# A change to a kernel

A Trainium2 kernel in Tile. Each change is traced through the code before it is run; then its result is given, and at the end why.

## The inputs

From the reference program:

~~~python
D_MODEL = 1024
BATCH = 1
SEQ = 512
DEPTH = 1
HEAD_DIM = 64
N_ATT_HEADS = 12
ATT_WIDTH = N_ATT_HEADS * HEAD_DIM
DILATED_PATTERNS = ((128, 1), (512, 4), (2048, 16))
ATT_BLOCK = 128
SSM_EXPAND = 2
SSM_INNER = SSM_EXPAND * D_MODEL
SSM_HEAD_DIM = 64
SSM_HEADS = SSM_INNER // SSM_HEAD_DIM
SSM_GROUPS = 8
SSM_STATE = 128
SSM_CONV = 4
SSM_CHUNK = 128
CONV_DIM = SSM_INNER + 2 * SSM_GROUPS * SSM_STATE
FFN_HIDDEN = 4 * D_MODEL
N_BRANCHES = 2
IN_SPLITS = (ATT_WIDTH, ATT_WIDTH, ATT_WIDTH, SSM_INNER, CONV_DIM, SSM_HEADS, N_BRANCHES * D_MODEL)
IN_PROJ_WIDTH = sum(IN_SPLITS)
RMS_EPS = 1e-6
D_MIX = D_MODEL
D_CONV = D_MIX // 2
D_RET = D_MIX - D_CONV
N_RET_HEADS = 4
RET_HEAD_DIM = D_RET // N_RET_HEADS
CONV_WIDTH = 31
CHUNK = 128
D_FF = ((8 * D_MODEL // 3 + 255) // 256) * 256
D_PLE = 256
ROPE_BASE = 10000.0
EPS = 1e-6
D_IN = 2 * D_CONV + 4 * D_RET
_drawn_inputs = setup_inputs
def setup_inputs(seed=0):
    out = dict(first_inputs(seed))
    for name, value in second_inputs(seed + 1).items():
        if name != "x":
            out[name + "_2"] = value
    return out
def setup_inputs(seed=0):
    import zlib
    import numpy as np
    out = dict(_drawn_inputs(seed))
    spreads = {}
    factors = {'b_gate': 8.0,
     'mix_pre_norm_2': 6.559,
     'conv_dw_b_2': 22.25,
     'conv_ln_w_2': 46.185,
     'conv_ln_b_2': 46.036,
     'mix_post_norm_2': 33.197,
     'ffn_pre_norm_2': 41.984,
     'ffn_post_norm_2': 174.815,
     'ple_post_norm_2': 200.0}
    for name, (base, spread) in spreads.items():
        noise = np.random.default_rng([zlib.crc32(name.encode()), seed]).standard_normal(out[name].shape)
        drawn = base * np.exp(spread * noise) if base else spread * noise
        out[name] = __import__('jax').numpy.asarray(drawn.astype(out[name].dtype))
    for name, factor in factors.items():
        out[name] = (out[name] * factor).astype(out[name].dtype)
    return out
~~~

## The kernel

This version passes the check below. Parts that the changes do not touch are left out, as marked.

~~~python
from contextlib import ExitStack
from types import SimpleNamespace
import concourse.bass as bass
import concourse.tile as tile
from concourse import mybir
from concourse._compat import with_exitstack
F32 = mybir.dt.float32
F32R = mybir.dt.float32r
AF = mybir.ActivationFunctionType
ALU = mybir.AluOpType
PSUM = bass.MemoryType.PSUM
P = 128
S = 512
D = 1024
NT = S // P
# ... lines 16 to 29 left out
def constants():
# ... lines 31 to 43 left out
    mult = ((delta >= 0) & (delta <= 128)) * 1 + ((delta >= 0) & (delta <= 512) & (delta % 4 == 0)) * 1 \
# ... lines 45 to 50 left out
    cos, sin = np.cos(ang).T.astype(f), np.sin(ang).T.astype(f)
# ... lines 52 to 61 left out
def kernel_body(
    ctx: ExitStack, tc: tile.TileContext,
    x, norm_mix_pre_w, w_in, b_gate, conv_w, conv_b, dt_bias, a_log, d_skip, ssm_norm_w,
    w_att_proj, w_ssm_proj, w_out, norm_mix_post_w, norm_ffn_pre_w, w_up, w_down,
# ... lines 66 to 69 left out
):
    nc = tc.nc
    act, dve, pool, pe, dma = nc.scalar, nc.vector, nc.gpsimd, nc.tensor, nc.sync
    const = ctx.enter_context(tc.tile_pool(name="const", bufs=1))
    wp = ctx.enter_context(tc.tile_pool(name="wp", bufs=1))
    wrp = ctx.enter_context(tc.tile_pool(name="wrp", bufs=2))
    wsp = ctx.enter_context(tc.tile_pool(name="wsp", bufs=6))
    nbp = ctx.enter_context(tc.tile_pool(name="nbp", bufs=2))
    smp = ctx.enter_context(tc.tile_pool(name="smp", bufs=4))
    psp = ctx.enter_context(tc.tile_pool(name="psp", bufs=8, space=PSUM))
    def ps_tile(name):
        return psp.tile([P, 512], F32, tag="ps", name=name)
    N = SimpleNamespace(extra=None, slots=0, pools=0)
# ... lines 83 to 104 left out
    def side(gen, delay=0.0, after=None):
        t = SimpleNamespace(gen=gen, ready=state.clock + delay, done=False, after=after)
        tasks.append(t)
        return t
    def require(*ts):
        for t in ts:
            while not t.done:
                live = [q for q in tasks if q.after is None or q.after.done]
                nxt = min(live, key=lambda q: q.ready)
                state.clock = max(state.clock, nxt.ready)
                run_stage(nxt)
    def free_size(ap):
        n = 1
# ... lines 118 to 130 stand in the diff
    c0_sb = const.tile([P, 3 * P + 32 + P + 16], F32, name="c0_sb")
    ident = c0_sb[:, 0:P]
    triu = c0_sb[:, P:2 * P]
    ones = c0_sb[:, 2 * P:3 * P]
    sel = const.tile([P, 32], F32R, name="sel")
    ones_r = const.tile([P, P], F32R, name="ones_r")
# ... lines 137 to 145 left out
    def norm_vec(v, name):
        t = nbp.tile([P, D], F32, tag="nb", name=name)
        dma.dma_start(t, bcast_rows(v, D))
        return t
    def slot(name):
        N.slots += 1
        if N.extra is not None and N.slots % 8 >= 6:
            return N.extra.tile([P, 2, 1024], F32R, tag="wx", name=name)
        return wsp.tile([P, 2, 1024], F32R, tag="ws", name=name)
    lo_eng = {"e": dve}
# ... lines 156 to 161 stand in the diff
            r = load()
            lo_eng["e"] = dve
            return r
        return f
    def load_fm(pieces, nk, name):
        raw = wrp.tile([P, 2048], F32, tag="wr", name=f"{name}r")
        width = sum(n for _, n in pieces)
        rv = raw[:, :nk * width].rearrange("p (k c) -> p k c", k=nk)
        c = 0
        for src, n in pieces:
            dma.dma_start(rv[:, :, c:c + n], src.rearrange("(k p) c -> p k c", p=P))
            c += n
        slots = []
        for m in range(width // P):
            s = slot(f"{name}s{m}")
            v = s[:, :, :nk * P].rearrange("p h (k c) -> p h k c", k=nk)
            split_weights(v[:, 0], v[:, 1], rv[:, :, m * P:(m + 1) * P])
            slots.append(v)
        return slots
    def load_tm(pieces, nk, per, name):
        raw = wrp.tile([P, 2048], F32, tag="wr", name=f"{name}r")
        width = sum(n for _, n in pieces)
        rv = raw[:, :nk * width].rearrange("p (k c) -> p k c", k=nk)
        c = 0
        for src, n in pieces:
            dma.dma_start(rv[:, :, c:c + n], src.rearrange("(k p) c -> p k c", p=P))
            c += n
        res = []
        for k in range(0, nk, per):
            m = min(per, nk - k)
            s = slot(f"{name}s{k}")
            v = s[:, :, :m * width].rearrange("p h (k c) -> p h k c", k=m)
            split_weights(v[:, 0], v[:, 1], rv[:, k:k + m, :])
            for j in range(m):
                res.append((v[:, 0, j, :], v[:, 1, j, :]))
        return res
    def fm_mm(ps, w, xf, ks, first=True, last=True, n0=0, n1=S):
        n = len(ks)
        for i, (kw, kx) in enumerate(ks):
            hi, lo = xf(kx, 0)[:, n0:n1], xf(kx, 1)[:, n0:n1]
            mm(ps[:, n0:n1], lhsT=w[:, 0, kw, :], rhs=hi, start=first and i == 0, stop=False)
# ... lines 203 to 216 stand in the diff
        dve.tensor_sub(dst[:, 1], src, dst[:, 0])
    units = []
    def unit(load, compute):
        units.append((load, compute))
    def step(fn):
        units.append((None, lambda _: fn()))
    AHEAD = 2
    def run_units():
        pend = []
        nxt = far = 0
        for i in range(len(units)):
# ... lines 228 to 233 left out
            while nxt <= min(far, len(units) - 1):
                pend.append(units[nxt][0]() if units[nxt][0] else None)
# ... lines 236 to 239 left out
    def rstd_of(parts, name):
        v = smp.tile([P, 1], F32, tag="ms", name=f"{name}v")
        if len(parts) == 2:
            dve.tensor_scalar(v, parts[0], parts[1], EPS, op0=ALU.add, op1=ALU.add)
        else:
            dve.tensor_scalar(v, parts[0], 1.0, EPS, op0=ALU.mult, op1=ALU.add)
# ... lines 246 to 248 left out
    def square_sum(src, junk, name):
        ss = smp.tile([P, 1], F32, tag="ss", name=f"{name}ss", bufs=8)
        act.activation(junk, src, AF.Square, scale=1.0 / 32.0, accum_out=ss)
        return ss
    def to_fm(src, u, t, name):
        for hf in range(2):
            ps = ps_tile(f"{name}{hf}")
            pv = ps.rearrange("p (k c) -> p k c", k=4)
            for k in range(4):
                tr(pv[:, k, :], src[:, (hf * 4 + k) * P:(hf * 4 + k + 1) * P], ident)
            sl = slice(hf * 4, hf * 4 + 4)
            act.copy(u[:, 0, sl, t * P:(t + 1) * P], pv)
            dve.tensor_sub(u[:, 1, sl, t * P:(t + 1) * P], pv, u[:, 0, sl, t * P:(t + 1) * P])
    def u_acc(u):
        return lambda k, hl: u[:, hl, k, :]
    up = ctx.enter_context(tc.tile_pool(name="up", bufs=1))
    spill = ctx.enter_context(tc.tile_pool(name="spill", bufs=1, space=bass.MemoryType.DRAM))
# ... lines 266 to 268 left out
    def next_u(name):
        return up.tile([P, 2, KD, S], F32R, tag="U", name=name)
    def pools(stack, *specs):
        for name, bufs, *rest in specs:
            kw = {"side": rest[0]} if rest else {}
            N.pools += 1
            setattr(N, name, stack.enter_context(tc.tile_pool(name=f"{name}_{N.pools}", bufs=bufs, **kw)))
    def ld(w, c, n, r0=0, nk=8, name=""):
        return lambda: load_fm([(w[r0:r0 + nk * P, c:c + n], n)], nk, name)
# ... lines 278 to 280 left out
    U = next_u("U1")
    XU = u_acc(U)
    u_ready = {}
# ... lines 284 to 327 left out
    x0p = x0s.enter_context(tc.tile_pool(name="x0", bufs=4, side="right"))
# ... lines 329 to 335 left out
    def first_norm(t):
        xn = x0p.tile([P, D], F32, tag="xn", name=f"xn_{t}", bufs=2)
        junk = x0p.tile([P, D], F32, tag="xj", name=f"xj_{t}", bufs=1)
        def gen():
# ... lines 340 to 344 left out
            if t == 0:
# ... lines 346 to 348 left out
                for h in range(2):
# ... lines 350 to 353 left out
                    sl = slice(4 * h, 4 * h + 4)
# ... lines 355 to 391 left out
        act.activation(e, ax, AF.Exp, scale=-1.0)
        dve.tensor_scalar(u1, e, 1.0, None, op0=ALU.add)
        act.activation(lu, u1, AF.Ln)
        act.activation(rr, lu, AF.Exp, scale=-1.0)
# ... lines 396 to 405 left out
        ps = ps_tile("dtps")
# ... lines 407 to 422 left out
    def v_first():
        def raw(name, rows, cols):
            r = wrp.tile([P, 2048], F32, tag="wr", name=f"{name}r")
            rv = r.rearrange("p (k c) -> p k c", k=4)
# ... lines 427 to 443 left out
        for j, (k0, nk) in enumerate(((0, 3), (3, 3), (6, 2))):
            r = x0p.tile([P, 864], F32, tag="wr1", name=f"wv2{j}r", bufs=3)
            rv = r[:, :nk * 288].rearrange("p (k c) -> p k c", k=nk)
# ... lines 447 to 452 left out
        pss = [ps_tile(f"v0_{t}") for t in range(NT)]
# ... lines 454 to 461 left out
        for j, rv in enumerate(rv1):
            nk = rv.shape[1]
# ... lines 464 to 477 left out
    def v_compute1(ws):
        for t in range(NT):
            ps = ps_tile(f"v1_{t}")
            tm_mm(ps[:, 0:288], ws, XU, t)
            act.copy(vT[:, t, 512:768], ps[:, 0:256])
            dve.tensor_copy(dtraw[:, t, :], ps[:, 256:288])
        v_end()
        held["dt"] = side(dt_math())
    w_v1 = v_first()
    unit(lambda: w_v1, v_compute1)
    AO = []
    slopes = alibi()
    OFF = [0, 128, 384, 768]
    def attention(qs, kk, kl, pr):
        ps_of = {}
        scs = []
        for e in range(2):
            h = 2 * pr + e
            G = scp.tile([P, 896], F32, tag="G", name=f"G{h}", bufs=1)
            dve.scalar_tensor_tensor(G, c1_sb[:, 0:896], -slopes[h], c1_sb[:, 896:1792], op0=ALU.mult, op1=ALU.add)
            sc = scp.tile([P, 1280], F32, tag=f"sc{e}", name=f"sc{h}", bufs=1)
            scs.append(sc)
            mx = smp.tile([P, NT], F32, tag="mx", name=f"mx{h}")
            ls = smp.tile([P, NT], F32, tag="ls", name=f"ls{h}")
            b0, b1, b2_ = (ps_tile(f"S{h}_{i}") for i in range(3))
            views = [b1[:, 384:512], b0[:, 0:256], b1[:, 0:384], b2_]
            for i in (1, 2, 0, 3):
                w = (i + 1) * P
                mm(views[i], lhsT=qs[e][:, i * P:(i + 1) * P], rhs=kk[e][:, 0:w], start=True, stop=False)
                mm(views[i], lhsT=qs[e][:, i * P:(i + 1) * P], rhs=kl[e][:, 0:w], start=False, stop=True)
            for i in (1, 2, 0, 3):
                w = (i + 1) * P
                dve.tensor_tensor_reduce(
                    out=sc[:, OFF[i]:OFF[i] + w], in0=views[i], in1=G[:, 384 - i * P:512], scale=0.125,
                    scalar=-3e38, op0=ALU.add, op1=ALU.max, accum_out=mx[:, i:i + 1])
            dve.tensor_scalar(mx, mx, -1.0, None, op0=ALU.mult)
            for i in range(NT):
                w = (i + 1) * P
                sl = sc[:, OFF[i]:OFF[i] + w]
                act.activation(sl, sl, AF.Exp, bias=mx[:, i:i + 1], accum_out=ls[:, i:i + 1])
            dve.reciprocal(ls, ls)
            for i in range(NT):
                w = (i + 1) * P
                sl = sc[:, OFF[i]:OFF[i] + w]
                dve.tensor_scalar(sl, sl, ls[:, i:i + 1], None, op0=ALU.mult)
            yield L_ATT[e]
        PTs = []
        for e in range(2):
            h = 2 * pr + e
            sc = scs[e]
            banks = [ps_tile(f"pt{h}_{b}") for b in range(3)]
            where = {0: (banks[0], 0), 1: (banks[1], 0), 2: (banks[2], 0), 3: (banks[1], 384)}
# ... lines 530 to 535 left out
            act.copy(PT[:, 0:512], banks[0])
            dve.tensor_copy(PT[:, 512:1024], banks[1])
            act.copy(PT[:, 1024:1280], banks[2][:, 0:256])
            PTs.append({0: PT[:, 0:512], 1: PT[:, 512:896], 2: PT[:, 1024:1280], 3: PT[:, 896:1024]})
            yield L_ATT[2 + e]
        po = ps_tile(f"o{pr}")
        for j in range(NT):
            for e in range(2):
                h = 2 * pr + e
                mm(po[64 * e:64 * e + 64, j * P:S], lhsT=vT[:, j, h * 64:(h + 1) * 64], rhs=PTs[e][j],
                   start=(j == 0), stop=(j == NT - 1))
        ao = N.aop.tile([P, 2, S], F32R, tag="ao", name=f"ao{pr}")
        split_fm(ao, po)
        AO.append(ao)
    def qk_compute(pr):
        def f(ws):
            qs = [qkp.tile([P, S], F32R, tag=f"qs{e}", name=f"qs{pr}_{e}") for e in range(2)]
            kk = [qkp.tile([P, S], F32R, tag=f"kk{e}", name=f"kk{pr}_{e}") for e in range(2)]
            kl = KL[pr % 2]
            own = [slice(0, 64), slice(64, 128)]
            ps = ps_tile(f"q{pr}")
            fm_mm(ps, ws[0], XU, KK8)
            for e in range(2):
                act.copy(qs[e][own[e]], ps[own[e]])
                dve.tensor_sub(qs[e][own[1 - e]], ps[own[e]], qs[e][own[e]])
            ps = ps_tile(f"k{pr}")
            fm_mm(ps, ws[1], XU, KK8)
            for e in range(2):
                act.copy(kk[e][own[e]], ps[own[e]])
                act.copy(kk[e][own[1 - e]], ps[own[e]])
                dve.tensor_sub(kl[e][own[e]], ps[own[e]], kk[e][own[e]])
            held["att", pr] = side(attention(qs, kk, kl, pr), 3.0, held.get(("att", pr - 1)))
        return f
    for pr in range(6):
        unit(ld2((wi[:, Q0 + pr * P:Q0 + (pr + 1) * P], P), (wi[:, K0 + pr * P:K0 + (pr + 1) * P], P), f"wqk{pr}"),
             qk_compute(pr))
    gt = {}
    def gate_compute(kind, i):
        def f(ws):
            for m in range(2):
                ps = ps_tile(f"g{kind}{i}_{m}")
                fm_mm(ps, ws[m], XU, KK8)
                blk = kind * 8 + 2 * i + m
                if kind == 0:
                    t = N.gap.tile([P, S], F32, name=f"gt{blk}")
                else:
                    t = N.gp.tile([P, S], F32, tag="cv", name=f"gt{blk}")
                act.activation(t, ps, AF.Sigmoid, bias=b_gateT[:, blk:blk + 1])
                if kind == 0:
                    gt[blk] = t
                else:
                    dma.dma_start(gs_dram[2 * i + m], t)
        return f
    def att_proj(i):
        def f(ws):
            require(*[held["att", pr] for pr in range(6)])
            for m in range(2):
                ps = ps_tile(f"ap{i}_{m}")
                fm_mm(ps, ws[m], lambda k, hl: AO[k][:, hl, :], [(k, k) for k in range(6)])
                t = gt[2 * i + m]
                dve.tensor_mul(t, ps, t)
                dma.dma_start(att_dram[2 * i + m], t)
        return f
    for i in range(4):
# ... lines 600 to 605 stand in the diff
        require(held["dt"])
        att.close()
        pools(ssd, ("yp", 8), ("accp", 1))
        N.ssm_acc = N.accp.tile([P, KD, S], F32, name="ssm_acc")
        pools(grp, ("gp", 2), ("g1", 1))
    step(open_ssd)
    Y = {}
    def conv_block(ps, blk, dst, name):
        acc = N.gp.tile([P, S], F32, tag="cv", name=f"cv{name}")
        act.activation(acc, ps, AF.Identity, scale=convT[:, 96 + blk:97 + blk], bias=conv_bT[:, blk:blk + 1])
        for j in range(1, 4):
            dve.scalar_tensor_tensor(acc[:, j:], ps[:, :S - j], convT[:, (3 - j) * 32 + blk:(3 - j) * 32 + blk + 1],
                                     acc[:, j:], op0=ALU.mult, op1=ALU.add)
        act.activation(dst, acc, AF.Silu)
    def ssd_group(g, xF, Bf, Cf, zs):
        gp, g1 = N.gp, N.g1
        hs = slice(4 * g, 4 * g + 4)
        xd = g1.tile([P, NT, 256], F32, tag="xd", name=f"xd{g}")
        xdd = g1.tile([P, 3, 256], F32, tag="xdd", name=f"xdd{g}")
        for cc in range(2):
            ps = ps_tile(f"xT{g}_{cc}")
# ... lines 627 to 630 left out
            p4 = ps.rearrange("p (c h q) -> p c h q", c=2, h=4)
            n = [P, 2, 4, 64]
            dve.tensor_tensor(xd[:, 2 * cc:2 * cc + 2].rearrange("p c (h q) -> p c h q", h=4), p4,
                              dt_sb[:, 2 * cc:2 * cc + 2, hs].unsqueeze(3).to_broadcast(n), op=ALU.mult)
            m = 2 - cc
            dve.tensor_tensor(xdd[:, 2 * cc:2 * cc + m].rearrange("p c (h q) -> p c h q", h=4), p4[:, 0:m],
                              wd[:, 2 * cc:2 * cc + m, hs].unsqueeze(3).to_broadcast([P, m, 4, 64]), op=ALU.mult)
# ... lines 638 to 641 left out
        act.copy(BT, pb[:, 0:384])
        pc = ps_tile(f"cb{g}")
        for c in range(NT):
            sl = slice(c * P, (c + 1) * P)
            mm(pc[:, sl], lhsT=Bf[:, sl], rhs=Cf[:, sl], start=True, stop=True)
        cbm = g1.tile([P, NT, P], F32, tag="cbm", name=f"cbm{g}")
        dve.tensor_tensor(cbm, pc.rearrange("p (c l) -> p c l", c=NT), triu.unsqueeze(1).to_broadcast([P, NT, P]),
                          op=ALU.mult)
        def decays(b):
            Ms, Cs = [], []
            for e in range(2):
                h = 4 * g + 2 * b + e
                pr_ = ps_tile(f"R{h}")
                mm(pr_, lhsT=sel[:, h:h + 1].to_broadcast([P, P]), rhs=A2, start=True, stop=True)
                dec = gp.tile([P, NT, P], F32, tag="dec", name=f"dec{h}")
                for c in range(NT):
                    act.activation(dec[:, c, :], pr_[:, c * P:(c + 1) * P], AF.Relu, scale=-1.0, bias=acs[:, c, h:h + 1])
                act.activation(dec, dec, AF.Exp, scale=-1.0)
# ... lines 660 to 664 left out
                Ms.append(M)
                Cs.append(Cp)
# ... lines 667 to 672 left out
        for c in range(3):
            mm(st[c], lhsT=BT[:, c * P:(c + 1) * P], rhs=xdd[:, c, :], start=True, stop=True)
        pv = g1.tile([P, 3, 4, 64], F32, tag="pv", name=f"pv{g}")
        n = [P, 4, 64]
        act.copy(pv[:, 0], st[0].rearrange("p (h q) -> p h q", h=4))
        for c in (1, 2):
            dve.tensor_tensor(pv[:, c], pv[:, c - 1], etot[:, c, hs].unsqueeze(2).to_broadcast(n), op=ALU.mult)
# ... lines 680 to 682 left out
        for b in range(2):
            Ms, Cs = nxt
            py = ps_tile(f"y{g}_{b}")
            for c in range(NT):
                for e in range(2):
                    hh = 2 * b + e
                    mm(py[64 * e:64 * e + 64, c * P:(c + 1) * P], lhsT=xd[:, c, hh * 64:(hh + 1) * 64],
                       rhs=Ms[e][:, c, :], start=True, stop=(c == 0))
                if c:
                    for e in range(2):
                        hh = 2 * b + e
                        mm(py[64 * e:64 * e + 64, c * P:(c + 1) * P], lhsT=pv[:, c - 1, hh, :],
# ... lines 695 to 699 left out
            dve.scalar_tensor_tensor(yb, xF[:, b, :], dskip[:, blk:blk + 1], py, op0=ALU.mult, op1=ALU.add)
            dve.tensor_mul(yb, yb, zs[:, b, :])
            ys.append(yb)
            yield L_SSD[2] if b == 0 else 0.0
        sq = [gp.tile([P, S], F32, tag=f"sq{b}", name=f"sq{g}_{b}", bufs=1) for b in range(2)]
        for b in range(2):
            act.activation(sq[b], ys[b], AF.Square)
# ... lines 707 to 709 left out
        split_fm(sr, sq[0])
        yield L_SSD[3]
        pn = ps_tile(f"gn{g}")
        mm(pn, lhsT=ones_r, rhs=sr[:, 0], start=True, stop=False)
        mm(pn, lhsT=ones_r, rhs=sr[:, 1], start=False, stop=True)
        rst = sq[1]
        act.activation(rst, pn, AF.Ln, scale=1.0 / 256.0, bias=eps_c[:, 0:1])
        act.activation(rst, rst, AF.Exp, scale=-0.5)
        for b in range(2):
            blk = 2 * g + b
            dve.scalar_tensor_tensor(ys[b], ys[b], ssm_wT[:, blk:blk + 1], rst, op0=ALU.mult, op1=ALU.mult)
            split_fm(yt[b], ys[b])
# ... lines 722 to 727 stand in the diff
                fm_mm(ps, ws[b], XU, KK8)
                conv_block(ps, 2 * g + b, xF[:, b, :], f"x{g}{b}")
            held["x"] = xF
# ... lines 731 to 736 stand in the diff
                fm_mm(ps, ws[j], XU, KK8)
                conv_block(ps, 16 + 8 * j + g, t, f"{nm}{g}")
                held[nm] = t
# ... lines 740 to 745 stand in the diff
                fm_mm(ps, ws[b], XU, KK8)
                act.activation(zs[:, b, :], ps, AF.Silu)
            held["ssd", g] = side(ssd_group(g, held["x"], held["B"], held["C"], zs), 0.0, held.get(("ssd", g - 1)))
# ... lines 749 to 754 stand in the diff
                fm_mm(ps, ws[m], lambda k, hl: Y[k][:, hl, :], KK8)
                act.copy(N.ssm_acc[:, 2 * i + m, :], ps)
        return f
    def gs_unit(i):
        unit(ld(wi, G0 + 1024 + 256 * i, 256, name=f"wgs{i}"), gate_compute(1, i))
    for g in range(GROUPS):
        unit(ld(wi, XBC0 + 256 * g, 256, name=f"wx{g}"), x_compute(g))
        unit(ld2((wi[:, B0 + g * P:B0 + (g + 1) * P], P), (wi[:, C0 + g * P:C0 + (g + 1) * P], P), f"wbc{g}"),
             bc_compute(g))
        if g == 4:
            gs_unit(0)
            for i in range(4):
                unit(ld(w_ssm_proj[0], 256 * i, 256, name=f"wsa{i}"), half_proj(i))
        unit(ld(wi, Z0 + 256 * g, 256, name=f"wz{g}"), z_compute(g))
    for i in range(1, 4):
        gs_unit(i)
    gts, outs, mxs, nts = ExitStack(), ExitStack(), ExitStack(), ExitStack()
    def open_mix():
        require(*[held["ssd", g] for g in range(4, 8)])
        grp.close()
        pools(outs, ("extra", 2, "right"))
        N.slots = 0
        pools(mxs, ("mixp", 8, "right"))
        pools(gts, ("gtp", 2))
    step(open_mix)
    MIX = []
    def ssm_proj(i):
        def f(ws):
            for m in range(2):
                b = 2 * i + m
                ga = N.gtp.tile([P, S], F32, tag="ga", name=f"ga{b}")
                dma.dma_start(ga, att_dram[b])
                gs = N.gtp.tile([P, S], F32, tag="gs", name=f"gs{b}")
                dma.dma_start(gs, gs_dram[b])
                ps = ps_tile(f"sq{b}")
                fm_mm(ps, ws[m], lambda k, hl: Y[8 + k][:, hl, :], KK8)
                acc = N.ssm_acc[:, b, :]
                dve.tensor_add(acc, ps, acc)
                dve.tensor_mul(acc, acc, gs)
                dve.tensor_add(acc, acc, ga)
                mx = N.mixp.tile([P, 2, S], F32R, tag="mix", name=f"mix{b}")
                split_fm(mx, acc)
                MIX.append(mx)
        return f
    for i in range(4):
        unit(ld(w_ssm_proj[0], 256 * i, 256, r0=1024, name=f"wsb{i}"), ssm_proj(i))
    H = []
    def open_out():
        gts.close()
        ssd.close()
        ph1.close()
        hp = ctx.enter_context(tc.tile_pool(name="hp", bufs=1))
        for t in range(NT):
            H.append(hp.tile([P, D], F32, name=f"h{t}"))
            dma.dma_start(H[t], x_v[t])
        pools(nts, ("ntp", 2), ("op", 1))
        N.wpost, N.wpre = norm_vec(norm_mix_post_w, "wpost1"), norm_vec(norm_ffn_pre_w, "wpre1")
        N.U = next_u("U2")
    step(open_out)
    def load_half(w, r0, nk, half, name):
        def f():
            r = []
            for k in range(0, nk, 4):
                m = min(4, nk - k)
                rows = w[r0 + k * P:r0 + (k + m) * P]
                r += load_tm([(rows[:, half * 512:(half + 1) * 512], 512)], m, 2, f"{name}_{half}_{k}")
            return r
        return f
    def finish(t, o, ss, wpre, u, name):
        r = rstd_of(ss, f"{name}p{t}")
        dve.scalar_tensor_tensor(H[t], o, r[:, 0:1], H[t], op0=ALU.mult, op1=ALU.add)
        src = H[t]
        if wpre is not None:
            s2 = square_sum(H[t], o, f"{name}q{t}")
            r = rstd_of([s2], f"{name}q{t}")
            dve.scalar_tensor_tensor(o, H[t], r[:, 0:1], wpre, op0=ALU.mult, op1=ALU.mult)
            src = o
        yield LAT_PRE if wpre is not None else LAT_RES
        to_fm(src, u, t, f"{name}f{t}")
    def evac_tm(o, ss, ps, t, half, first, last, name):
        if t not in o:
            o[t] = N.op.tile([P, D], F32, tag=f"o{t}", name=f"{name}o{t}")
        hs = slice(half * 512, (half + 1) * 512)
        sl = o[t][:, hs]
        if last:
            junk = N.ntp.tile([P, 512], F32, tag="junk", name=f"{name}j{half}{t}")
        if first and last:
            ss[t, half] = square_sum(ps, junk, f"{name}{half}{t}")
            dve.tensor_mul(sl, ps, N.wpost[:, hs])
        elif first:
            act.copy(sl, ps)
        else:
            dve.tensor_add(sl, ps, sl)
            if last:
                ss[t, half] = square_sum(sl, junk, f"{name}{half}{t}")
                dve.tensor_mul(sl, sl, N.wpost[:, hs])
    LAT_PRE, LAT_RES = 8.5, 6.0
    TILE_ORDER = ((0, 0), (0, 1), (1, 0), (1, 1), (0, 2), (0, 3), (1, 2), (1, 3))
    def tm_layer(w, slices, xf, key, name, between=None, drop_extra=False):
        o, ss = {}, {}
        last = len(slices) - 1
        def comp(si, half):
            k0, nk = slices[si]
            def f(ws):
                for t in range(NT):
                    ps = ps_tile(f"{name}{si}_{half}_{t}")
                    tm_mm(ps, ws, xf, t, kx0=k0)
                    evac_tm(o, ss, ps, t, half, si == 0, False, name)
            return f
        def comp_last(ws):
            k0, nk = slices[last]
            for half, t in TILE_ORDER:
                ps = ps_tile(f"{name}{last}_{half}_{t}")
                tm_mm(ps, ws[half * nk:(half + 1) * nk], xf, t, kx0=k0)
                evac_tm(o, ss, ps, t, half, last == 0, True, name)
                if half == 1:
                    u_ready[key, t] = side(finish(t, o[t], [ss[t, 0], ss[t, 1]], N.wpre, N.U, name))
        for si, (k0, nk) in enumerate(slices):
            if between is not None:
                between(si)
            loads = [load_half(w, k0 * P, nk, half, f"{name}w{si}") for half in range(2)]
            if si < last:
                for half in range(2):
                    unit(loads[half], comp(si, half))
            else:
                def load_last():
                    r = loads[0]() + loads[1]()
                    if drop_extra:
                        N.extra = None
                    return r
                unit(load_last, comp_last)
    def split_run(slots, key, name, done=None):
        xf = u_acc(N.U)
        pss = [ps_tile(f"{name}{m}") for m in range(len(slots))]
        for n0 in (0, 256):
            require(*[u_ready[key, t] for t in range(n0 // P, n0 // P + 2)])
            for m, w in enumerate(slots):
                fm_mm(pss[m], w, xf, KK8, n0=n0, n1=n0 + 256)
# ... lines 893 to 921 stand in the diff
        if si == 0:
            unit(lambda: ld(w_up[0], 0, 256, name="wup0")() + ld(w_up[0], 256, 256, name="wup1")(), up_first)
        for i in range(*n):
            unit(ld(w_up[0], 256 * i, 256, name=f"wup{i}"), up_compute(i))
        if si == 3:
            step(next_ffn)
# ... lines 928 to 944 stand in the diff
        dma.dma_start(c2_sb, c2)
        N.COS, N.SIN = c2_sb[:, 0:512], c2_sb[:, 512:1024]
        N.DECT = [c2_sb[:, 1024 + h * P:1024 + (h + 1) * P] for h in range(4)]
        N.QDEC = [c2_sb[:, 1536 + h * P:1536 + (h + 1) * P] for h in range(4)]
        N.KDEC = [c2_sb[:, 2048 + h:2049 + h] for h in range(4)]
        N.u_cv = [N.cvp.tile([P, PADC + S], F32, name=f"ucv{b}") for b in range(4)]
        for b in range(4):
            dve.memset(N.u_cv[b][:, 0:PADC], 0.0)
        N.v2 = N.cvp.tile([P, NT, 512], F32, name="v2")
        N.pt = nbp.tile([P, D], F32, tag="nb", name="pt")
        dma.dma_start(N.pt.rearrange("p (t d) -> p t d", t=NT), p_2[0, 0].rearrange("(t p) d -> p t d", p=P))
# ... lines 956 to 961 left out
    def conv_taps():
# ... lines 963 to 968 left out
        for b in range(4):
# ... lines 970 to 972 left out
            act.activation(ps, u_cv[b][:, PADC:], AF.Identity, scale=wcol(PADC, b), bias=dw_bT[:, b:b + 1])
# ... lines 974 to 976 left out
            for k in range(n_dve):
                dve.scalar_tensor_tensor(ps, u_cv[b][:, k:k + S], wcol(k, b), ps, op0=ALU.mult, op1=ALU.add)
                if (k + 1) * NPT // n_dve > done:
                    kp = n_dve + done
                    if done == 0:
                        act.activation(accp, u_cv[b][:, kp:kp + S], AF.Identity, scale=wcol(kp, b))
                    else:
                        prod = temp("prod", f"prod{b}_{kp}")
                        act.activation(prod, u_cv[b][:, kp:kp + S], AF.Identity, scale=wcol(kp, b))
                        pool.tensor_add(accp, accp, prod)
# ... lines 987 to 992 left out
            elif b > 1:
                dve.tensor_add(sm, sm, cacc[b])
        yield 2.5
        ps = ps_tile("lnmu")
        mm(ps, lhsT=ones, rhs=sm, start=True, stop=True)
        sq = [temp(tag, f"lnsq{i}") for i, tag in enumerate(("accp", "prod", "prod"))]
        for b in range(4):
            dve.scalar_tensor_tensor(cacc[b], ps, -1.0 / 512.0, cacc[b], op0=ALU.mult, op1=ALU.add)
        for b in range(3):
            act.activation(sq[b], cacc[b], AF.Square)
        dve.tensor_add(sq[0], sq[0], sq[1])
        act.activation(sq[1], cacc[3], AF.Square)
# ... lines 1005 to 1007 left out
        ps = ps_tile("lnvar")
        mm(ps, lhsT=ones, rhs=sq[0], start=True, stop=True)
        act.activation(sq[1], ps, AF.Ln, scale=1.0 / 512.0, bias=eps_c[:, 0:1])
# ... lines 1011 to 1027 left out
        split_run([ws[m] for m in (0, 2, 1, 3)], "U3", "u2f", done)
    def u_second(ws):
        pss = []
# ... lines 1031 to 1057 left out
    def retention(h, q, k):
# ... lines 1059 to 1065 left out
        pss = ps_tile(f"rs{h}")
        for c in range(NT):
            sl = slice(c * P, (c + 1) * P)
# ... lines 1069 to 1088 left out
        for c in range(NT):
            sl = slice(c * P, (c + 1) * P)
# ... lines 1091 to 1099 left out
        mm(pn, lhsT=ones, rhs=sq, start=True, stop=True)
        act.activation(sq, pn, AF.Ln, scale=1.0 / 128.0, bias=eps_c[:, 0:1])
        act.activation(sq, sq, AF.Exp, scale=-0.5)
# ... lines 1103 to 1107 left out
        def f(ws):
            q = N.rqp.tile([P, S], F32, tag="rq", name=f"rq{h}")
            k = N.rqp.tile([P, S], F32, tag="rk", name=f"rk{h}")
            for j, dst in enumerate((q, k)):
                ps = ps_tile(f"rqk{h}_{j}")
                fm_mm(ps, ws[j], u_acc(N.U), KK8)
                rotary(dst, ps, f"{h}{j}")
            if h == 3:
                held["pT"] = side(pp_transpose())
            held["ret", h] = side(retention(h, q, k), L_RET[0], held.get(("ret", h - 1)))
        return f
    def hg_compute(i):
        def f(ws):
            for m in range(2):
                h = 2 * i + m
                ps = ps_tile(f"hg{h}")
                fm_mm(ps, ws[m], u_acc(N.U), KK8)
                sg = N.rqp.tile([P, S], F32, tag="hg", name=f"hg{h}")
                act.activation(sg, ps, AF.Silu)
                held["hg", h] = sg
# ... lines 1128 to 1141 left out
        N.pT = [ux[:, :, k, :] for k in range(2)]
# ... lines 1143 to 1148 left out
    def pp_compute(ws):
        require(held["pT"])
        pT = N.pT
        for half in range(2):
            hs = slice(half * 512, (half + 1) * 512)
# ... lines 1154 to 1161 left out
        N.wpost, N.wpre = norm_vec(mix_post_norm_2, "wpost3"), norm_vec(ffn_pre_norm_2, "wpre3")
        N.U = next_u("U4")
# ... lines 1164 to 1168 left out
        def f():
            r = []
            for half in range(2):
                r += load_tm([(wo2[r0:r0 + 512, half * 512:(half + 1) * 512], 512)], 4, 2, f"wo2{r0}_{half}")
            return r
        return f
    def wo2_ret(ws):
        xf = lambda k, hl: YR[k][:, hl, :]
# ... lines 1177 to 1205 left out
        N.slots = 0
        pools(f2, ("rp2", 12), ("rtp2", 2))
    def gated(pg, pu, m):
        rt = N.rtp2.tile([P, S], F32, tag="rt2", name=f"rt2_{m}")
# ... lines 1210 to 1216 left out
    def gu_first(ws):
        pss = split_run(ws, "U4", "guf")
# ... lines 1219 to 1222 left out
        def f(ws):
            pg = ps_tile(f"gg{m}")
            fm_mm(pg, ws[0], u_acc(N.U), KK8)
            pu = ps_tile(f"gu{m}")
            fm_mm(pu, ws[1], u_acc(N.U), KK8)
            gated(pg, pu, m)
        return f
    def pp_load():
        N.pp = [N.rp2.tile([P, D], F32, tag="r2", name=f"pp{t}") for t in range(NT)]
# ... lines 1232 to 1234 left out
        N.wpost, N.wpre = norm_vec(ffn_post_norm_2, "wpost4"), None
        N.U = next_u("U5")
# ... lines 1237 to 1245 left out
    tm_layer(w_ffn_down_2[0], [(0, 8), (8, 8), (16, 6)], lambda k, hl: R2[k][:, hl, :], "U5", "d2",
             between=gu_between)
# ... lines 1248 to 1250 left out
        N.wpost = norm_vec(ple_post_norm_2, "wpost5")
    step(open_ple)
    def ple_compute(ws):
        for half, t in TILE_ORDER:
# ... lines 1255 to 1259 left out
            for c0_, c1_ in (((512, 768), (768, 1024)) if end else ((half * 512, (half + 1) * 512),)):
# ... lines 1261 to 1263 left out
                sl = o5[t][:, c0_:c1_]
                act.activation(sl, ps[:, 0:c1_ - c0_], AF.Sigmoid)
                dve.tensor_mul(sl, sl, N.pp[t][:, c0_:c1_])
                junk = N.ntp.tile([P, 512], F32, tag="junk", name=f"plej{c0_}{t}")
# ... lines 1268 to 1272 left out
                    s01 = smp.tile([P, 1], F32, tag="ss", name="s01", bufs=8)
# ... lines 1274 to 1289 left out
def kernel(**inputs):
# ... lines 1291 to 1299 left out
    for name, a in given.items():
        arrays[f"in_{name}_dram"] = a
        args.append(nc.dram_tensor(f"in_{name}_dram", a.shape, _mybir.dt.from_np(a.dtype), kind="ExternalInput").ap())
    for i, (shape, dtype) in enumerate(_OUTS):
        dt = _mybir.dt.from_np(_np.dtype(dtype))
        args.append(nc.dram_tensor(f"out_{i}_dram", shape, dt, kind="ExternalOutput").ap())
# ... lines 1306 to 1310 left out
~~~

## The check

Each version is built for the chip and then run in the instruction-level simulator with its race detector on. The run must end, and the outputs must be finite and agree with the reference within bounds. A version can fail by a data race, a semaphore race, a deadlock, NaN or inf, wrong values, a read of memory that it has not written, or a refusal by the build. The simulator fills memory that was never written with NaN and refuses most reads of bytes that still belong to an earlier tile. Tile gives a tile its slot at its first write; tiles of one tag take their slots in the order in which the code first writes them, while other ready work may be reordered; a deadlock over slots is found when the kernel is built.

## Change 1, to the kernel above

~~~diff
--- before.py
+++ after.py
@@ -118,13 +118,13 @@
         for d in ap.shape[1:]:
             n *= d
         return n
-    def mm(o, lhsT, rhs, start, stop):
+    def mm(o, lhsT, rhs, start, stop, shared=False):
         n, m = free_size(o), free_size(lhsT)
         if lhsT.dtype == F32R:
             cost(max(n, 256) / 2400.0)
         else:
             cost(max(4 * n, 256) / 2400.0 * (0.55 if m <= 64 else 1.0))
-        pe.matmul(o, lhsT=lhsT, rhs=rhs, start=start, stop=stop)
+        pe.matmul(o, lhsT=lhsT, rhs=rhs, start=start, stop=stop, skip_group_check=shared)
     def tr(o, i, idn):
         cost(0.109)
         pe.transpose(o, i, idn)
@@ -156,6 +156,9 @@
     def split_weights(dst_hi, dst_lo, src):
         act.copy(dst_hi, src)
         lo_eng["e"].tensor_sub(dst_lo, src, dst_hi)
+    def split_negated(dst_hi, dst_lo, src):
+        act.activation(dst_hi, src, AF.Copy, scale=-1.0)
+        dve.scalar_tensor_tensor(dst_lo, src, -1.0, dst_hi, op0=ALU.mult, op1=ALU.subtract)
     def lo_on_pool(load):
         def f():
             lo_eng["e"] = pool
@@ -203,14 +206,14 @@
             mm(ps[:, n0:n1], lhsT=w[:, 0, kw, :], rhs=lo, start=False, stop=False)
             mm(ps[:, n0:n1], lhsT=w[:, 1, kw, :], rhs=hi, start=False, stop=last and i == n - 1)
             poll()
-    def tm_mm(ps, ws, xf, t, kx0=0, first=True, last=True):
+    def tm_mm(ps, ws, xf, t, kx0=0, first=True, last=True, shared=False):
         n = len(ws)
         for i, (hi, lo) in enumerate(ws):
             xh = xf(kx0 + i, 0)[:, t * P:(t + 1) * P]
             xl = xf(kx0 + i, 1)[:, t * P:(t + 1) * P]
-            mm(ps, lhsT=xh, rhs=hi, start=first and i == 0, stop=False)
-            mm(ps, lhsT=xh, rhs=lo, start=False, stop=False)
-            mm(ps, lhsT=xl, rhs=hi, start=False, stop=last and i == n - 1)
+            mm(ps, lhsT=xh, rhs=hi, start=first and i == 0, stop=False, shared=shared)
+            mm(ps, lhsT=xh, rhs=lo, start=False, stop=False, shared=shared)
+            mm(ps, lhsT=xl, rhs=hi, start=False, stop=last and i == n - 1, shared=shared)
             poll()
     def split_fm(dst, src):
         act.copy(dst[:, 0], src)
@@ -600,6 +603,31 @@
         unit(ld(wi, G0 + 256 * i, 256, name=f"wga{i}"), gate_compute(0, i))
     for i in range(4):
         unit(ld(w_att_proj[0], 256 * i, 256, nk=6, name=f"wap{i}"), att_proj(i))
+    def quarters(w, k0, nk):
+        v = w[k0 * P:(k0 + nk) * P].rearrange("(j h p) c -> h p j c", h=2, p=P)
+        return {(i, j): v[i][:, :, 512 * j:512 * j + 512] for i in range(2) for j in range(2)}
+    def weight_sums(w, k0, nk, name):
+        B = quarters(w, k0, nk)
+        T = {}
+        for i in (1, 3, 2, 4):
+            t = spill.tile([nk // 2 * P, 512], F32, name=f"{name}t{i}")
+            T[i] = t.rearrange("(j p) c -> p j c", p=P)
+        def copy(i, src):
+            return [lambda: dma.dma_start(T[i], src)]
+        def add(i, src):
+            return [lambda j=j: pool.dma_start(T[i][:, j:j + 2], src[:, j:j + 2], accum_op=ALU.add)
+                    for j in range(0, nk // 2, 2)]
+        ops = (copy(1, B[0, 0]) + copy(3, B[1, 1]) + add(1, B[0, 1]) + add(3, B[0, 1]) + copy(2, T[1])
+               + add(2, B[1, 1]) + copy(4, T[2]) + add(4, B[1, 0]))
+        return B, T, ops
+    dn_sums = [weight_sums(w_down[0], 8 * s, 8, f"dn{s}") for s in range(4)]
+    background = []
+    for a, b in ((0, 1), (2, 3)):
+        for x, y in zip(dn_sums[a][2], dn_sums[b][2]):
+            background += [x, y]
+    def behind():
+        if background:
+            background.pop(0)()
     ssd = ExitStack()
     grp = ExitStack()
     def open_ssd():
@@ -722,6 +750,7 @@
             Y[blk] = yt[b]
     def x_compute(g):
         def f(ws):
+            behind()
             xF = N.gp.tile([P, 2, S], F32, tag="xF", name=f"xF{g}")
             for b in range(2):
                 ps = ps_tile(f"px{g}_{b}")
@@ -731,6 +760,7 @@
         return f
     def bc_compute(g):
         def f(ws):
+            behind()
             for j, nm in enumerate("BC"):
                 t = N.gp.tile([P, S], F32, tag=nm, name=f"{nm}{g}")
                 ps = ps_tile(f"p{nm}{g}")
@@ -740,6 +770,7 @@
         return f
     def z_compute(g):
         def f(ws):
+            behind()
             zs = N.gp.tile([P, 2, S], F32, tag="zs", name=f"zs{g}")
             for b in range(2):
                 ps = ps_tile(f"pz{g}_{b}")
@@ -749,6 +780,7 @@
         return f
     def half_proj(i):
         def f(ws):
+            behind()
             require(*[held["ssd", g] for g in range(4)])
             for m in range(2):
                 ps = ps_tile(f"sp{i}_{m}")
@@ -893,29 +925,108 @@
                 if done and n0:
                     done(m, pss)
         return pss
-    tm_layer(w_out[0], [(0, 8)], lambda k, hl: MIX[k][:, hl, :], "U2", "wo")
+    tm_layer(w_out[0], [(0, 8)], lambda k, hl: MIX[k][:, hl, :], "U2", "wo", drop_extra=True)
+    def load_q(src, nk, name, negated=False):
+        def f():
+            raw = wrp.tile([P, 2048], F32, tag="wr", name=f"{name}r")
+            rv = raw[:, :nk * 512].rearrange("p (k c) -> p k c", k=nk)
+            dma.dma_start(rv, src)
+            res = []
+            for k in range(0, nk, 2):
+                m = min(2, nk - k)
+                sl = slot(f"{name}s{k}")
+                v = sl[:, :, :m * 512].rearrange("p h (k c) -> p h k c", k=m)
+                (split_negated if negated else split_weights)(v[:, 0], v[:, 1], rv[:, k:k + m, :])
+                res += [(v[:, 0, j, :], v[:, 1, j, :]) for j in range(m)]
+            return res
+        return f
+    XI = {"A11": 0, "A12": 1, "A22": 2, "s3": 3, "s1": 4, "s2": 5, "s4": 6}
+    def pair_operands(q, name):
+        dve.tensor_sub(q[:, 4:6], q[:, 1:2].to_broadcast([P, 2, 256]), q[:, 0:4:3])
+        dve.tensor_sub(q[:, 6], q[:, 0], q[:, 5])
+        dve.tensor_sub(q[:, 7], q[:, 2], q[:, 6])
+        X = N.xp.tile([P, 2, 7, 256], F32R, tag="X", name=name)
+        for a, b, n in ((0, 0, 1), (1, 2, 6)):
+            act.copy(X[:, 0, a:a + n], q[:, b:b + n])
+            dve.tensor_sub(X[:, 1, a:a + n], q[:, b:b + n], X[:, 0, a:a + n])
+        return X
+    PRODUCTS = (("n1", "A11", "B11", "x", ((0, 0, -1),)), ("p2", "A12", "B21", "v", ((0, 0, 1),)),
+                ("p5", "s1", "t1", "y", ((1, 1, 1),)), ("p3", "s4", "B22", "y", ((0, 1, 1),)),
+                ("p6", "s2", "t2", "x", ((0, 1, 1),)), ("p7", "s3", "t3", "x", ((1, 1, 1),)),
+                ("p4", "A22", "t4", "x", ((1, 0, -1),)))
+    LAST_OF = {(0, 0): "p2", (0, 1): "p6", (1, 0): "p4", (1, 1): "p7"}
+    def tm_strassen(w, sums, slices, pairs, key, name, between):
+        o, ss = {}, {}
+        last = len(slices) - 1
+        seen = set()
+        def product(si, prod, banks):
+            pname, a, _, bank, uses = prod
+            idx = XI[a]
+            k0, nk = slices[si]
+            def f(ws):
+                fresh = (si, bank) not in banks
+                if fresh:
+                    banks[si, bank] = [ps_tile(f"{name}{si}{bank}{tt}") for tt in range(2)]
+                for tt in range(2):
+                    ps = banks[si, bank][tt]
+                    tm_mm(ps, ws, lambda k, hl: pairs[k0 // 2 + k][:, hl, idx], tt, first=fresh, shared=True)
+                    for rh, ch, sign in uses:
+                        t = 2 * rh + tt
+                        if t not in o:
+                            o[t] = N.op.tile([P, D], F32, tag=f"o{t}", name=f"{name}o{t}")
+                        hs = slice(512 * ch, 512 * ch + 512)
+                        sl = o[t][:, hs]
+                        if (t, ch) not in seen:
+                            seen.add((t, ch))
+                            if sign > 0:
+                                act.copy(sl, ps)
+                            else:
+                                act.activation(sl, ps, AF.Copy, scale=-1.0)
+                        elif sign > 0:
+                            dve.tensor_add(sl, ps, sl)
+                        else:
+                            dve.tensor_sub(sl, sl, ps)
+                        if si == last and LAST_OF[rh, ch] == pname:
+                            junk = N.ntp.tile([P, 512], F32, tag="junk", name=f"{name}j{ch}{t}")
+                            ss[t, ch] = square_sum(sl, junk, f"{name}{ch}{t}")
+                            dve.tensor_mul(sl, sl, N.wpost[:, hs])
+                            if (t, 1 - ch) in ss:
+                                u_ready[key, t] = side(finish(t, o[t], [ss[t, 0], ss[t, 1]], N.wpre, N.U, name))
+            return f
+        for si, (k0, nk) in enumerate(slices):
+            between(si)
+            B, T, _ = sums[si]
+            banks = {}
+            for prod in PRODUCTS:
+                wn = prod[2]
+                src = B[int(wn[1]) - 1, int(wn[2]) - 1] if wn[0] == "B" else T[int(wn[1])]
+                unit(load_q(src, nk // 2, f"{name}w{si}{prod[0]}", prod[0] in ("n1", "p4")), product(si, prod, banks))
     ffn = ExitStack()
-    R = {}
-    def relu_sq(ps, m):
-        rt = N.rtp.tile([P, S], F32, tag="rt", name=f"rt{m}")
-        act.activation(rt, ps, AF.Relu)
-        dve.tensor_mul(rt, rt, ps)
-        r = N.rp.tile([P, 2, S], F32R, tag="r", name=f"r{m}")
-        split_fm(r, rt)
-        R[m] = r
+    XP = {}
+    def relu_sq(pss, i):
+        q = N.qp.tile([P, 8, 256], F32, tag="q", name=f"q{i}")
+        for j, ps in enumerate(pss):
+            sl = q[:, 2 * j:2 * j + 2].rearrange("p a c -> p (a c)")
+            act.activation(sl, ps, AF.Relu)
+            act.activation(sl, sl, AF.Square)
+        XP[i] = pair_operands(q, f"x{i}")
     def open_ffn():
         mxs.close()
-        pools(ffn, ("rp", 12), ("rtp", 2))
+        outs.close()
+        pools(ffn, ("xp", 4), ("qp", 2))
     def up_first(ws):
         open_ffn()
-        for m, ps in enumerate(split_run(ws, "U2", "upf")):
-            relu_sq(ps, m)
+        pss = split_run(ws, "U2", "upf")
+        for i in range(2):
+            relu_sq(pss[2 * i:2 * i + 2], i)
     def up_compute(i):
         def f(ws):
+            pss = []
             for m in range(2):
                 ps = ps_tile(f"up{i}_{m}")
                 fm_mm(ps, ws[m], u_acc(N.U), KK8)
-                relu_sq(ps, 2 * i + m)
+                pss.append(ps)
+            relu_sq(pss, i)
         return f
     def up_between(si):
         n = {0: (2, 5), 1: (5, 9), 2: (9, 13), 3: (13, 16)}[si]
@@ -928,17 +1039,15 @@
     def next_ffn():
         N.wpost, N.wpre = norm_vec(norm_ffn_post_w, "wpost2"), norm_vec(mix_pre_norm_2, "wpre2")
         N.U = next_u("U3")
-    tm_layer(w_down[0], [(8 * s, 8) for s in range(4)], lambda k, hl: R[k][:, hl, :], "U3", "dn", between=up_between,
-             drop_extra=True)
+    DN = [(8 * s, 8) for s in range(4)]
+    tm_strassen(w_down[0], dn_sums, DN, XP, "U3", "dn", up_between)
     w2 = w_in_2[0]
     b2, b2t = ExitStack(), ExitStack()
     PADC = CONV2 - 1
     YC, YR = {}, {}
     def open_b2():
         ffn.close()
-        N.extra = None
         nts.close()
-        outs.close()
         pools(b2, ("yrp", 8))
         pools(b2t, ("c2p", 1), ("cvp", 1), ("rqp", 2), ("rt1", 2))
         c2_sb = N.c2p.tile([P, 2052], F32, name="c2_sb")
~~~

### Trace

1. The diff in order.
 - `mm` and `tm_mm` gain `shared`, passed on as `skip_group_check`.
 - `split_negated` writes hi/lo of minus the source.
 - `quarters` and `weight_sums` add 16 DRAM tiles of [512, 512] F32 in `spill`, filled by a list of closures named `background`, popped by `behind()`.
 - `behind()` is called in `x_compute`, `bc_compute`, `z_compute` and `half_proj`.
 - `w_out`'s layer now drops `extra`; `load_q`, `pair_operands` and `tm_strassen` replace `w_down`'s `tm_layer`; pools `xp` (4) and `qp` (2) replace `rp` and `rtp`; `outs.close()` moves into `open_ffn`.

2. Are the A operands right? `relu_sq` puts block 2i into q0, q1 (token halves) and block 2i+1 into q2, q3, so q0=A11, q1=A21, q2=A12, q3=A22. `q[:, 0:4:3]` picks q0 and q3, so q4=A21-A11 and q5=A21-A22. Then q6=A11-q5 and q7=A12-q6. The copies `((0, 0, 1), (1, 2, 6))` place q0 at X0 and q2..q7 at X1..X6, which matches `XI`: s3 at 3, s1 at 4, s2 at 5, s4 at 6.

3. Are the intended B sums right? t1=B11+B12, t3=B22+B12, t2=t1+B22, t4=t2+B21.
 - C11 = -n1+p2 = A11B11+A12B21.
 - Bank y after `p3` is s1t1+s4B22; bank x after `p6` is -A11B11+s2t2. Their sum reduces to A11B12+A12B22.
 - C22 = s1t1 + (n1+p6+p7) = A21B12+A22B22.
 - C21 = -(n1+p6+p7-A22t4) = A21B11+A22B21.

 The algebra holds, provided the T tiles hold complete sums.

4. PSUM accumulation: does bank x survive being read between products? `first=fresh` gives start only on the first product in each bank; later matmuls find the written bits set and add. The Trainium skill's PSUM page says VectorE and ScalarE accesses leave those bits alone and that a synchronised read in the middle of a group is allowed. Each `ps_tile` is a full bank, so no other group clears these bits. Banks x, v and y take 6 of 8 tiles, leaving two for `to_fm`.

5. Does `xp` with 4 slots jam? Before slice 0, `up_first` makes X0 and X1 and `range(2, 5)` makes X2..X4, five in all. X4's first write waits until slice 0's `p4` has read X0. Slice 0 reads `pairs[0..3]` only, and its weight splits and banks do not need X4; q4 simply holds one of two `qp` slots. Slice 1 similarly reads X4..X7 while X8 waits. In slice 3, X12..X15 fit exactly. Other ready work may go ahead of the waiting write, so no cycle appears.

6. Does dropping `extra` leave a stale pool? `load_last` sets `N.extra = None` after both halves have loaded, and the later up loads follow it in `units`. `mxs.close()` precedes `outs.close()`, the reverse of their opening in `open_mix`. Each `load_q` takes two `ws` slots out of six and fills raw exactly: 4*512=2048. Neither breaks.

7. Are the DMA additions legal? `accum_op=ALU.add` is issued on `pool`; the Trainium skill's DMA page ties accumulate to the GpSimd path. The same page warns that an accumulate beside another access to the same bytes loses writes, so order matters: the T tiles come from a Tile pool, whose tracker orders copy(1), add(1), copy(2, T[1]), and the two adds per sum cover disjoint j ranges 0:2 and 2:4. That applies to whatever is actually issued.

8. Who issues those DMAs, and are all of them issued? Each entry of `background` is a lambda; nothing moves until `background.pop(0)()` runs. With nk=8, `range(0, nk // 2, 2)` gives j=0 and 2, so an `add` yields 2 entries and a `copy` 1. Per slice: copy1, copy3, add1 (2), add3 (2), copy2, add2 (2), copy4, add4 (2), which is 12. Four slices make 48, and `background += [x, y]` appends them as separate entries.

9. How many pops? `behind()` pops one. `x_compute(g)`, `bc_compute(g)` and `z_compute(g)` each form one unit per g; `SSM_GROUPS = 8`, and `require(*[held["ssd", g] for g in range(4, 8)])` fixes the last group as 7. That is 24 calls. `half_proj(i)` runs for i in 0..3 at `g == 4`, giving 4 more. The total is 28 against 48. Could an unprinted line drain the rest? `background` and `behind` are defined by this diff, and its hunks contain just these four calls; unchanged lines cannot name them.

10. Which entries ran? Pops 1 to 24 finish slices 0 and 1, the (0, 1) pairing. Pops 25 to 28 are copy1 of slice 2, copy1 of slice 3, copy3 of slice 2 and copy3 of slice 3. The remaining 20 never execute: every add for slices 2 and 3, and both copies that create their T2 and T4.

11. Following it on: slices 0 and 1 read complete T tiles. In slice 2, `p5` loads T[1], which holds only B11, a wrong operand though finite. Then `p6` takes `src = T[2]`, a `spill` tile with no writer anywhere, and `dma.dma_start(rv, src)` reads it. `p4` does the same with T[4], and slice 3 repeats both. T[2] has no first write; even if it has an address, its bytes were never written and hold NaN.

12. Remaining places. `split_negated` computes -src-hi in one DVE op on SBUF operands, consistent with the hi part. `LAST_OF` marks the true final contribution for each quadrant (p2, p6, p4, p7), and `finish` starts only when both halves have their sums. `next_ffn` sets `wpost2` and U3 before slice 3. The SBUF total cannot be formed from the printed lines: `xp`+`qp` take 72 KiB where `rp`+`rtp` took 52 and `extra` 16.

13. Weighing: the unwritten T2 and T4 of slices 2 and 3 are certain on every schedule, since the pop count is fixed while the program is built. The incomplete T1 and T3 would give wrong values, but those show only at the final comparison; NaN downstream would be a consequence of the same unwritten read. The forecast is a failure on the read of a `spill` tile that nothing has written, met first at the T[2] load of slice 2.

Verdict before the run: it reads memory that it has not written, or goes out of bounds (chance of passing: 4 in 100).

### Result

The version produced NaN or inf.

~~~text
NonfiniteError: dn2t2_427 has 262144 nan elements, 100%
~~~

## Trying a fix

Steps 9 to 11 of the trace found this fault. In `dn2t2_427`, `dn2` is slice 2 and `t2` is `T[2]`; 262144 is 512*512, so every element is NaN. The 427 is likely a suffix added to the name. Two pops per `behind()` cover the 48 entries.

~~~diff
--- before.py
+++ after.py
@@ -627,5 +627,5 @@
             background += [x, y]
     def behind():
-        if background:
+        for _ in range(min(2, len(background))):
             background.pop(0)()
     ssd = ExitStack()
~~~

The 28 calls of `behind()` can now take 56 entries, and the list of 48 is empty after 24 calls, before any `load_q` is traced. The list order is unchanged, so each copy still precedes its additions and each sum its reader. No tile or pool grows. What remains is a fault in slices 2 and 3 that the NaN hid, or an effect of the denser DMAs on the schedule; both look unlikely, since slices 0 and 1 use the same code. Chance of passing: 88 in 100.

The patched version passed the check.

The run bears out that two pops per call let every sum be made before it is read, which cures the fault; the patched version was not run on a chip. It adds no order and keeps the whole change. It gives up some spreading, as the 48 entries now go out over 24 calls. Nothing ties the count to the calls: a loop in `open_mix` that empties `background` would be the place for that.

## Why change 1 failed

The rule comes from the code: a closure in `background` issues its DMA only when `behind()` pops it, and Tile orders only DMAs that were issued. A sum is therefore usable only if its last entry is popped before the `load_q` that reads it. Before the change `tm_layer` loaded `w_down` straight from the kernel's input, so no DRAM tile had to be filled first.

The values would be wrong on a chip too: its DRAM tile would hold whatever was left there, and no sum (not run).

The trace in hindsight. Steps 8 to 11 decided it, and their counts hold. Of the 20 entries that were never popped, 16 are adds and 4 are copies. Step 13 and the verdict filed the failure under unwritten memory, where the run reports the same tile as NaN. Step 11 left open whether an unwritten `spill` tile has an address at all; the result settles that the build went through and the run reported NaN. Step 9 took eight groups from `SSM_GROUPS` and the `require` over `range(4, 8)`, because the definition of `GROUPS` is left out. The second fault that step 10 names, T1 and T3 of slices 2 and 3 lacking their additions, is real by the same count, and the patched version cures it with the first. The algebra of step 3 also recounts correctly.

To carry over. When a change queues work as closures and drains them one per call from existing units, count the queued entries and the calls, and check that the last entry is issued before its result is first read.
